# A change to a kernel

A Trainium2 kernel in Tile. Each change is traced through the code before it is run; then its result is given, and at the end why.

## The inputs

From the reference program:

~~~python
D_MODEL = 1024
BATCH = 1
SEQ = 1024
DEPTH = 1
GRID_W = 64
CTX_LEN = 256
N_MIXERS = 2
RMS_EPS = 1e-6
S5_GROUP = 16
S5_GROUPS = D_MODEL // S5_GROUP
S5_STATE = 64
S5_DT_MIN = 1e-3
S5_DT_MAX = 1e-1
SSD_EXPAND = 2
SSD_D_INNER = SSD_EXPAND * D_MODEL
SSD_HEAD_DIM = 64
SSD_HEADS = SSD_D_INNER // SSD_HEAD_DIM
SSD_GROUPS = 8
SSD_STATE = 128
SSD_CONV = 5
SSD_CHUNK = 128
SSD_CONV_CH = SSD_D_INNER + 2 * SSD_GROUPS * SSD_STATE
SSD_PROJ = SSD_D_INNER + SSD_CONV_CH + 2 * SSD_HEADS
SSD_DT_MIN = 1e-3
SSD_DT_MAX = 1e-1
N_EXPERTS = 16
N_EXPERT_GROUPS = 4
EXPERTS_PER_GROUP = N_EXPERTS // N_EXPERT_GROUPS
TOP_K = 2
D_EXPERT = 512
F32 = jnp.float32
kernel_name = 'hybrid_s5_ssd_moe_prefix_dit'
~~~

The reference program's inputs, by name, type and shape:

~~~text
x: float32 [1, 1024, 1024]
c: float32 [1, 1024]
ctx: float32 [1, 256, 1024]
c_ctx: float32 [1024]
mod_w: float32 [1, 1024, 6144]
mod_b: float32 [1, 6144]
norm1_g: float32 [1, 1024]
norm2_g: float32 [1, 1024]
final_g: float32 [1024]
s5_lam_re: float32 [1, 2, 64, 64]
s5_lam_im: float32 [1, 2, 64, 64]
s5_log_dt: float32 [1, 2, 64]
s5_b_re: float32 [1, 64, 64, 16]
s5_b_im: float32 [1, 64, 64, 16]
s5_c_re: float32 [1, 64, 16, 64]
s5_c_im: float32 [1, 64, 16, 64]
s5_d: float32 [1, 1024]
s5_glu_w: float32 [1, 1024, 2048]
s5_glu_b: float32 [1, 2048]
ssd_in_w: float32 [0, 1024, 6208]
ssd_conv_w: float32 [0, 5, 4096]
ssd_conv_b: float32 [0, 4096]
ssd_dt_bias: float32 [0, 2, 32]
ssd_a_log: float32 [0, 2, 32]
ssd_d: float32 [0, 32]
ssd_norm_g: float32 [0, 2048]
ssd_out_w: float32 [0, 2048, 1024]
router_w: float32 [1024, 16]
router_b: float32 [16]
moe_w1: float32 [1, 16, 1024, 512]
moe_w3: float32 [1, 16, 1024, 512]
moe_w2: float32 [1, 16, 512, 1024]
~~~

## The kernel

This version passes the check below. Parts that the changes do not touch are left out, as marked.

~~~python
import math
from contextlib import ExitStack
import concourse.bass as bass
import concourse.tile as tile
from concourse import mybir
from concourse._compat import with_exitstack
F32 = mybir.dt.float32
F16 = mybir.dt.float16
I32 = mybir.dt.int32
AF = mybir.ActivationFunctionType
ALU = mybir.AluOpType
PSUM = bass.MemoryType.PSUM
DRAM = bass.MemoryType.DRAM
P = 128
D = 1024
NG = 64
T = 8
NB = 8
NBATCH = NG // NB
CH = 128
CC = 32
CS = CC + CH
NE = 16
FE = 512
MAGIC = 12582912.0
TWO_PI = 2.0 * math.pi
WS = 64.0
EPS = 1e-6
def _split(v, bits):
    m, e = math.frexp(v)
    s = 2.0 ** bits
    return math.ldexp(round(m * s) / s, e)
@with_exitstack
def hybrid_kernel(ctx, tc, x, xg, ctxs, ctxt, cc, mod_w, mod_b, n1g, n2g, fg, lam_re, lam_im, log_dt,
                  b_ri, c_ri, d_rep, glu_w, glu_b, router_w, router_b, w1, w3, w2, out):
    nc = tc.nc
    V, S, G, PE = nc.vector, nc.scalar, nc.gpsimd, nc.tensor
    def tt(o, a, b, op, eng=None):
        (eng or V).tensor_tensor(out=o, in0=a, in1=b, op=op)
    def ts(o, a, s1, s2, op0, op1=None, eng=None):
        if op1 is None:
            (eng or V).tensor_scalar(o, a, s1, None, op0=op0)
        else:
            (eng or V).tensor_scalar(o, a, s1, s2, op0=op0, op1=op1)
    def stt(o, a, s, b, op0, op1):
        V.scalar_tensor_tensor(out=o, in0=a, scalar=s, in1=b, op0=op0, op1=op1)
    def rsqrt(pool, o, v, n, w, nm):
        it = pool.tile([P, w], I32, tag="rsi", name=f"rsi{nm}")
        a = pool.tile([P, w], F32, tag="rsa", name=f"rsa{nm}")
        ts(it[:n], v.bitcast(I32), 1, None, ALU.arith_shift_right)
        ts(it[:n], it[:n], -1.0, 1597463007.0, ALU.mult, ALU.add)
        y = it[:n].bitcast(F32)
        for i in range(3):
            tt(a[:n], y, y, ALU.mult)
            stt(a[:n], a[:n], -0.5, v, ALU.mult, ALU.mult)
            d = o if i == 2 else y
            stt(d, a[:n], 1.5, y, ALU.add, ALU.mult)
    def bc(ap, dims):
        return bass.AP(tensor=ap.tensor, offset=ap.offset, ap=[list(ap.ap[0])] + dims)
    ctx.enter_context(tc.manual_schedule())
    dr = ctx.enter_context(tc.tile_pool(name="dr", bufs=1, space=DRAM))
    cp = ctx.enter_context(tc.tile_pool(name="cp", bufs=1))
    rawp = ctx.enter_context(tc.tile_pool(name="rawp", bufs=1))
    rawt = [rawp.tile([P, 2048], F32, name=f"raw{i}") for i in range(4)]
    nld = [0]
    def ld(name):
        nld[0] += 1
        return rawt[(nld[0] - 1) % 4]
    ident = cp.tile([P, P], F32, name="ident")
    ii = cp.tile([P, P], I32, name="ii")
    G.iota(ii, pattern=[[1, P]], base=0, channel_multiplier=-1)
    ts(ident, ii, 0.0, None, ALU.is_equal)
    tri = cp.tile([P, P], F16, name="tri")
    ts(tri, ii, 0.0, None, ALU.is_gt)
    ones = cp.tile([P, P], F16, name="ones")
    V.memset(ones, 1.0)
    lst = cp.tile([P, P], I32, name="lst")
    dst = cp.tile([P, P], I32, name="dst")
    nei = cp.tile([P, NE], I32, name="nei")
    nki = cp.tile([P, NE], I32, name="nki")
    jsel = [cp.tile([P, P], F32, name=f"jsel{i}") for i in range(2)]
    modd = dr.tile([2, 6 * D], F32, name="modd")
    TW = D + 2
    tokd = dr.tile([D, TW], F32, name="tokd")
    x1d = dr.tile([D + P, D], F32, name="x1d")
    gstack = ExitStack()
    gtp = gstack.enter_context(tc.tile_pool(name="gtp", bufs=1))
    gT = [gtp.tile([P, NBATCH, 2, 4, CH], F16, name=f"gT{i}") for i in range(2)]
    with ExitStack() as sx:
        mp = sx.enter_context(tc.tile_pool(name="mp", bufs=1))
        px = sx.enter_context(tc.tile_pool(name="px", bufs=4, space=PSUM))
        pm_ = sx.enter_context(tc.tile_pool(name="pm", bufs=1, space=PSUM))
        pz = sx.enter_context(tc.tile_pool(name="pz", bufs=3, space=PSUM))
        def mbank(name):
            return pz.tile([P, 512], F32, tag="m", name=name)
        bb = mp.tile([P, NG, 2, 16], F32, name="bb")
        cr = mp.tile([P, NG, 2, 16], F32, name="cr")
        wg = [mp.tile([P, T, NG], F32, name=f"wg{i}") for i in range(3)]
        wy = [mp.tile([P, T, NG], F32, name=f"wy{i}") for i in range(2)]
        m8 = mp.tile([P, NG], F32, name="m8")
        f8 = mp.tile([P, NG], F32, name="f8")
        gs = mp.tile([P, 4, NG], F32, name="gs")
        rx = mp.tile([P, T], F32, name="rx")
        rc = mp.tile([P, T], F32, name="rc")
        sm = mp.tile([P, P], F32, name="sm")
        dk = mp.tile([P, 16, 16], F32, name="dk")
        dre = mp.tile([P, 16], F32, name="dre")
        em = mp.tile([P, 16], F32, name="em")
        ij = mp.tile([P, CS], F32, name="ij")
        hpi = mp.tile([P, 1], F32, name="hpi")
        sc = mp.tile([P, 8, 2], F32, name="sc")
        ccs = mp.tile([P, 8, 2], F32, name="ccs")
        bpads = [mp.tile([P, 4, 2, 32], F32, name=f"bpad{i}") for i in range(3)]
        def mod_load(part, kb):
            wt = ld(f"mw{part}_{kb}")
            nc.sync.dma_start(wt, mod_w[kb * P:(kb + 1) * P, part * 2048:(part + 1) * 2048])
            return wt
        def mod_mm(part, kb, wt, pm):
            for j in range(4):
                PE.matmul(pm[32 * j:32 * j + 2, :], sc[:, kb, :], wt[:, j * 512:(j + 1) * 512],
                          start=(kb == 0), stop=(kb == 7), tile_position=(0, 32 * j))
        def mod_out(part, pm):
            bt = rawp.tile([P, 512], F32, tag="mb", bufs=1, name=f"mb{part}")
            for j in range(4):
                nc.sync.dma_start(bt[32 * j:32 * j + 2, :],
                                  bass.AP(tensor=mod_b.tensor, offset=mod_b.offset + part * 2048 + j * 512, ap=[[0, 2], [1, 512]]))
            for j in range(4):
                sl = slice(32 * j, 32 * j + 2)
                o0 = part * 2048 + j * 512
                tt(bt[sl, :], pm[sl, :], bt[sl, :], ALU.add)
                nc.sync.dma_start(modd[:, o0:o0 + 512], bt[sl, :])
        with tc.tile_pool(name="dp", bufs=1) as dp:
            cnt = [0]
            def tmp(n=NG):
                cnt[0] += 1
                return dp.tile([P, n], F32, name=f"dt{cnt[0]}")
# ... lines 137 to 141 left out
            br = dp.tile([P, NG, 2, 16], F32, name="br")
# ... lines 143 to 148 left out
            pm0 = pm_.tile([P, 512], F32, tag="pm", name="pm0")
            cw = []
            for kb in range(4):
                cw.append(mod_load(0, kb))
            G.iota(ij, pattern=[[1, CS]], base=0, channel_multiplier=0, allow_small_or_imprecise_dtypes=True)
            for bp in bpads:
                G.memset(bp, 0.0)
            L2H = _split(math.log(2.0), 12)
            L2L = math.log(2.0) - L2H
            def vexp(o, y, n):
                k, r, p, yc = tmp(n), tmp(n), tmp(n), tmp(n)
                ki = dp.tile([P, n], I32, name=f"ki{cnt[0]}")
# ... lines 161 to 191 left out
            ts(k, k, -MAGIC, None, ALU.add)
            tt(f8, f8, k, ALU.subtract)
            h, z, p1, p2, sh, cs = tmp(), tmp(), tmp(), tmp(), tmp(), tmp()
            ts(h, r, 0.5, None, ALU.mult)
# ... lines 196 to 202 left out
            pw = [dp.tile([P, 9, NG], F32, name=f"pw{i}") for i in range(2)]
# ... lines 204 to 215 left out
            def power(lo, n):
# ... lines 217 to 224 left out
                tt(a2, xi, bi_, ALU.mult)
                tt(pw[0][:, lo:lo + n], a1, a2, ALU.subtract)
                tt(a1, xr, bi_, ALU.mult)
                tt(a2, xi, br_, ALU.mult)
# ... lines 229 to 238 left out
            tt(qr, t1, t3, ALU.add)
            tt(qi, t4, t2, ALU.subtract)
            tt(qr, qr, den, ALU.mult)
            tt(qi, qi, den, ALU.mult)
            u1 = dp.tile([P, NG, 16], F32, name="u1")
            u2 = dp.tile([P, NG, 16], F32, name="u2")
            def b16(a):
                return bc(a, [[1, NG], [0, 16]])
            power(2, 1)
            power(3, 2)
            power(5, 4)
            F, B_ = slice(0, 64), slice(64, 128)
            for i in range(2):
                sg = -1.0 if i else 1.0
                S.activation(wg[i][F], pw[i][F, 7::-1], AF.Copy)
                S.activation(wg[i][B_], pw[i][B_, 0:8], AF.Copy)
                S.activation(wy[i][F], pw[i][F, 1:9], AF.Copy, scale=sg)
                S.activation(wy[i][B_], pw[i][B_, 8:0:-1], AF.Copy, scale=sg)
            S.activation(wg[2], wg[1], AF.Copy, scale=-1.0)
            tt(u1, br[:, :, 0], b16(qr), ALU.mult)
            tt(u2, br[:, :, 1], b16(qi), ALU.mult)
            tt(bb[:, :, 0], u1, u2, ALU.subtract)
            tt(u1, br[:, :, 1], b16(qr), ALU.mult)
            tt(u2, br[:, :, 0], b16(qi), ALU.mult)
            tt(bb[:, :, 1], u1, u2, ALU.add)
        V.tensor_copy(sm, ident)
        tt(sm[:, :112], ident[:, :112], ident[:, 16:], ALU.add)
        V.tensor_copy(em, ident[:, 0:16])
        for j in range(1, 4):
            tt(em, em, ident[:, 32 * j:32 * j + 16], ALU.add)
        tt(dk, bc(dre, [[1, 16], [0, 16]]), bc(em, [[0, 16], [1, 16]]), ALU.mult)
        V.memset(hpi, math.pi / 2)
        wk = sx.enter_context(tc.tile_pool(name="wk", bufs=1))
        NQ = NG // 4
        st = {}
        def prep_tables(Q):
            g0 = 4 * Q
            gsl = slice(g0, g0 + 4)
            def b1(a, ri):
                return bc(a[:, g0, ri], [[32, 4], [0, T], [1, 16]])
            def wb(a):
                return bc(a[:, 0, g0:g0 + 1], [[1, 4], [NG, T], [0, 16]])
            pr = [wk.tile([P, 4, T * 16], F32, tag=f"G{i}", name=f"G{Q}_{i}") for i in range(4)]
            for i, (ri, w) in enumerate(((0, 0), (1, 2), (0, 1), (1, 0))):
                tt(pr[i].rearrange("p g (s k) -> p g s k", k=16), b1(bb, ri), wb(wg[w]), ALU.mult, G)
            bp = bpads[Q % 3]
            for d in range(2):
                hs = slice(64 * d, 64 * d + 64)
                G.tensor_copy(bp[hs, :, :, 16 * d:16 * d + 16], bb[hs, gsl])
            ye = wk.tile([P, 4, 2, 10, 16], F32, tag="Y", bufs=3, name=f"Y{Q}")
            ya = wk.tile([P, 4, T, 16], F32, tag="ya", name=f"ya{Q}")
            yb_ = wk.tile([P, 4, T, 16], F32, tag="yb", name=f"yb{Q}")
            for ri in range(2):
                tt(ya, b1(cr, 0), wb(wy[ri]), ALU.mult, G)
                tt(yb_, b1(cr, 1), wb(wy[1 - ri]), ALU.mult, G)
                tt(ye[:, :, ri, 1:9], ya, yb_, ALU.subtract if ri else ALU.add, G)
            st["pr", Q], st["Y", Q], st["bp", Q] = pr, ye, bp
        def prep_gt(Q):
            pr = st.pop(("pr", Q))
            gt = wk.tile([P, 4, 2, P], F32, tag="GT", bufs=3, name=f"GT{Q}")
            for ri in range(2):
                pb = mbank(f"pgt{Q}_{ri}")
                for i in range(4):
                    for a in range(2):
                        PE.matmul(pb[:, i * P:(i + 1) * P], pr[2 * ri + a][:, i], ident, is_transpose=True,
                                  start=(a == 0), stop=(a == 1))
                S.activation(gt[:, :, ri], pb.rearrange("p (g m) -> p g m", g=4), AF.Copy)
            st["GT", Q] = gt
        def prep_k(Q):
            ye, bp = st["Y", Q], st.pop(("bp", Q))
            for ri in range(2):
                S.activation(ye[:, :, ri, 0::9], bc(cr[:, 4 * Q, ri], [[32, 4], [0, 2], [1, 16]]), AF.Copy, scale=-1.0 if ri else 1.0)
            if Q % 2 == 0:
                st["ks"] = wk.tile([P, 2, 160], F32, tag="ks", name=f"ks{Q}")
            ks = st["ks"]
            q = Q % 2
            pk = mbank(f"pk{Q}")
            for j in range(4):
                for ri in range(2):
                    PE.matmul(pk[32 * j:32 * j + 32, :160], bp[:, j, ri], ye[:, j, ri].rearrange("p t k -> p (t k)"),
                              start=(ri == 0), stop=(ri == 1), tile_position=(0, 32 * j))
            S.activation(ks[:, q], pk[:, :160], AF.Copy)
            if q == 0:
                return
            b = Q // 2
            pq = mbank(f"pq{b}")
            pqv = pq[:, :32].rearrange("p (q k) -> p q k", k=16)
            PE.matmul(pqv, sm, ks[:, :, 0:16], start=True, stop=True)
            tt(ks[:, :, 0:16], pqv, dk[:, 2 * b:2 * b + 2], ALU.add)
            Ld = dr.tile([8, 16, 15, 16], F32, name=f"Ld{b}")
            for j in range(4):
                nc.sync.dma_start(Ld[j::4, :, 7:15].rearrange("q k j m -> k q (j m)"), ks[32 * j:32 * j + 16, :, 0:128])
                nc.sync.dma_start(Ld[j::4, :, 0:7].rearrange("q k j m -> k q (j m)"), ks[32 * j + 16:32 * j + 32, :, 32:144])
            mt_ = wk.tile([P, 8, P], F32, tag="M", bufs=2, name=f"M{b}")
            for s in range(T):
                nc.sync.dma_start(mt_[16 * s:16 * s + 16], Ld[:, :, 7 - s:15 - s].rearrange("g k j m -> k g (j m)"))
            st["M", b] = mt_
        def prep_rot(b):
            g0 = 8 * b
            sn = wk.tile([P, 8, CS], F32, tag="sn", bufs=2, name=f"sn{b}")
            co = wk.tile([P, 8, CS], F32, tag="co", bufs=2, name=f"co{b}")
            tt(sn, bc(ij, [[0, 8], [1, CS]]), bc(f8[:, g0:g0 + 1], [[1, 8], [0, CS]]), ALU.mult)
            ts(co, sn, MAGIC, -MAGIC, ALU.add, ALU.add)
            tt(sn, sn, co, ALU.subtract)
            S.activation(co, sn, AF.Abs)
            S.activation(sn, sn, AF.Sin, scale=TWO_PI)
            S.activation(co, co, AF.Sin, scale=-TWO_PI, bias=hpi)
            st["sn", b], st["co", b] = sn, co
        def load_x(Q):
            xq = wk.tile([P, 4, T, 16], F32, tag="xq", bufs=2, name=f"xq{Q}")
            nc.sync.dma_start(xq, xg[:, 4 * Q:4 * Q + 4])
            if Q % 4 == 0:
                cq = wk.tile([P, 4, T, 16], F32, tag="cq", bufs=2, name=f"cq{Q}")
                for j in range(4):
                    nc.sync.dma_start(cq[32 * j:32 * j + 32], ctxt[:, 4 * (Q + j):4 * (Q + j) + 4])
                st["c"] = cq
            st["x", Q] = (xq, st["c"])
        def prep_u(Q):
            g0 = 4 * Q
            xq, cq = st.pop(("x", Q))
            tt(xq, xq, bc(rx, [[0, 4], [1, T], [0, 16]]), ALU.mult)
            if Q % 4 == 0:
                tt(cq, cq, bc(rc, [[0, 4], [1, T], [0, 16]]), ALU.mult)
            j = 32 * (Q % 4)
            pb = mbank(f"pu{Q}")
            pc = mbank(f"pc{Q}")
            for i in range(4):
                PE.transpose(pc[:, i * CC:(i + 1) * CC], cq[j:j + 32, i].rearrange("c s k -> c (s k)"), ident[j:j + 32, j:j + 32])
            for i in range(4):
                PE.transpose(pb[:, i * P:(i + 1) * P], xq[:, i].rearrange("c s k -> c (s k)"), ident)
            uc = wk.tile([P, 4, CC], F32, tag="uc", name=f"uc{Q}")
            S.activation(uc, pc[:, :4 * CC].rearrange("p (g c) -> p g c", c=CC), AF.Copy)
            u = wk.tile([P, 4, CC + CS], F32, tag="U", bufs=3, name=f"U{Q}")
            for i in range(4):
                S.activation(u[:, i, CC:CS], pb[:, i * P:(i + 1) * P], AF.Identity,
                             scale=gs[:, 1, g0 + i:g0 + i + 1], bias=gs[:, 0, g0 + i:g0 + i + 1])
            tt(uc, uc, bc(gs[:, 3, g0:g0 + 1], [[1, 4], [0, CC]]), ALU.mult, G)
            tt(u[:, :, 0:CC], uc, bc(gs[:, 2, g0:g0 + 1], [[1, 4], [0, CC]]), ALU.add, G)
            G.tensor_copy(u[:, :, CS:], u[:, :, 0:CC])
            st["U", Q] = u
        def x_mm(n):
            Q, h = divmod(n, 2)
            gt, u = st["GT", Q], st["U", Q]
            xb = [px.tile([P, 512], F32, tag="x", name=f"xb{n}_{i}") for i in range(2)]
            for i in range(2):
                gl = 2 * h + i
                for ri in range(2):
                    o = xb[i][:, ri * CS:(ri + 1) * CS]
                    PE.matmul(o[0:64], gt[:, gl, ri, 0:64], u[:, gl, 0:CS], start=True, stop=True, tile_position=(0, 0))
                    PE.matmul(o[64:128], gt[:, gl, ri, 64:128], u[:, gl, CS + CC - 1:CC - 1:-1],
                              start=True, stop=True, tile_position=(0, 64))
            st["X", n] = xb
        def chain(n):
            Q, h = divmod(n, 2)
            b, gb = Q // 2, 4 * (Q % 2) + 2 * h
            g = 4 * Q + 2 * h
            xb = st.pop(("X", n))
            sn, co = st["sn", b], st["co", b]
            xv = [b_[:, :2 * CS].rearrange("p (r c) -> p r c", r=2) for b_ in xb]
            r2 = wk.tile([P, 2, 2, CS], F32, tag="r2", name=f"r2_{n}")
            def rb(t, i, lo, w):
                return bc(t[:, gb + i, lo:], [[0, 2], [1, w]])
            for i in range(2):
                tt(r2[:, i], xv[i][:, ::-1], rb(sn, i, 0, CS), ALU.mult)
            for i in range(2):
                tt(xv[i], xv[i], rb(co, i, 0, CS), ALU.mult)
            for ri in range(2):
                for i in range(2):
                    tt(xv[i][:, ri], xv[i][:, ri], r2[:, i, ri], ALU.subtract if ri else ALU.add)
            for ri in range(2):
                for i in range(2):
                    V.tensor_tensor_scan(xv[i][:, ri], bc(m8[:, g + i:g + i + 1], [[0, CS]]), xv[i][:, ri], 0.0,
                                         op0=ALU.mult, op1=ALU.add)
            lo = CC - 1
            sv = [x_[:, :, lo:lo + CH] for x_ in xv]
            r3 = r2
            for i in range(2):
                tt(r3[:, i, :, :CH], sv[i][:, ::-1], rb(sn, i, lo, CH), ALU.mult)
            for i in range(2):
                tt(sv[i], sv[i], rb(co, i, lo, CH), ALU.mult)
            hq = wk.tile([P, 2, 2, CH], F32, tag="hq", bufs=2, name=f"hq{n}")
            for ri in range(2):
                for i in range(2):
                    tt(hq[:, i, ri], sv[i][:, ri], r3[:, i, ri, :CH], ALU.add if ri else ALU.subtract)
            st["hq", n] = hq
        def hcopy(n):
            hq = st.pop(("hq", n))
            hf = wk.tile([P, 2, 2, CH], F32, tag="hf", bufs=2, name=f"hf{n}")
            S.activation(hf[0:64], hq[0:64], AF.Copy)
            S.activation(hf[64:128], hq[64:128, :, :, ::-1], AF.Copy)
            st["hf", n] = hf
        def y_mm(n):
            Q, h = divmod(n, 2)
            b, gb = Q // 2, 4 * (Q % 2) + 2 * h
            hf, u, ye, mt_ = st.pop(("hf", n)), st["U", Q], st["Y", Q], st["M", b]
            yb = mbank(f"y{n}")
            for i in range(2):
                yo = yb[:, i * P:(i + 1) * P]
                PE.matmul(yo, u[:, 2 * h + i, CC:CS], mt_[:, gb + i], start=True, stop=False)
                for ri in range(2):
                    PE.matmul(yo, hf[:, i, ri], ye[:, 2 * h + i, ri, 1:9].rearrange("p t k -> p (t k)"),
                              start=False, stop=(ri == 1))
            if n % 4 == 0:
                st["gx"] = wk.tile([P, T, P], F32, tag="gx", name=f"gx{b}")
            gx = st["gx"]
            S.activation(gx[:, :, gb * 16:(gb + 2) * 16].rearrange("p t (g k) -> p g t k", k=16),
                         yb[:, :256].rearrange("p (g t k) -> p g t k", g=2, t=T), AF.Gelu_apprx_tanh)
        def g_tr(b):
            gx = st["gx"]
            for q in range(2):
                pb = mbank(f"pgx{b}_{q}")
                for i in range(4):
                    PE.transpose(pb[:, i * P:(i + 1) * P], gx[:, 4 * q + i], ident)
                pv = pb.rearrange("p (t c) -> p t c", t=4)
                S.activation(gT[q][:, b, 0], pv, AF.Copy)
                tt(gT[q][:, b, 1], pv, gT[q][:, b, 0], ALU.subtract)
        ss = mp.tile([P, T], F32, name="ssx")
        sc_ = mp.tile([P, T], F32, name="ssc")
        def stat_load(src, n, q):
            xc = ld("")
            nc.scalar.dma_start(xc[:n], src[:, q * 2048:(q + 1) * 2048])
            return xc
        def stat_sq(xc, n, q, acc):
            for i in range(2):
                s = 2 * q + i
                S.activation(xc[:n, i * D:(i + 1) * D], xc[:n, i * D:(i + 1) * D], AF.Square, accum_out=acc[:n, s:s + 1])
        xcs = []
        for q in range(4):
            mod_mm(0, q, cw[q], pm0)
            xcs.append(stat_load(ctxs, CC, q))
        for q in range(4):
            stat_sq(xcs[q], CC, q, sc_)
            cw.append(mod_load(0, 4 + q))
        xcs = []
        for q in range(4):
            mod_mm(0, 4 + q, cw[4 + q], pm0)
            xcs.append(stat_load(x, P, q))
        for q in range(4):
            stat_sq(xcs[q], P, q, ss)
        for n, acc, o, nm in ((CC, sc_, rc, "c"), (P, ss, rx, "x")):
            ts(acc[:n], acc[:n], 1.0 / D, EPS, ALU.mult, ALU.add)
            rsqrt(mp, o[:n], acc[:n], n, T, nm)
        for j in range(1, 4):
            nc.sync.dma_start(rc[32 * j:32 * j + 32], rc[:CC])
        mod_out(0, pm0)
        mt = mp.tile([P, 4, 16], F32, name="mt")
        n1 = mp.tile([P, 16], F32, name="n1")
# ... lines 486 to 489 left out
        load_x(0)
        load_x(1)
        prep_tables(0)
        prep_gt(0)
        prep_k(0)
        prep_rot(0)
        prep_tables(1)
        prep_gt(1)
        prep_k(1)
        for m in range(2):
            stt(mt[:NG, 2 * m + 1, :], mt[:NG, 2 * m + 1, :], 1.0, n1[:NG], ALU.add, ALU.mult)
        mx = wk.tile([NG, 4, T, 16], F32, tag="U", bufs=3, name="mx")
        V.tensor_copy(mx, bc(mt[:NG], [[16, 4], [0, T], [1, 16]]))
        pg = mbank("pg")
        for v in range(4):
            PE.matmul(pg[:, v * NG:(v + 1) * NG], mx[:, v].rearrange("p s k -> p (s k)"), ident[:NG, :NG], start=True, stop=True)
        V.tensor_copy(gs.rearrange("p v g -> p (v g)"), pg[:, :4 * NG])
        prep_u(0)
        prep_u(1)
        x_mm(0)
        pmx = None
        for Q in range(NQ):
            nx = Q + 2
            n = 2 * Q
            if nx < NQ:
                load_x(nx)
                prep_tables(nx)
            if Q < 8:
                if Q % 4 == 0:
                    pmx = pm_.tile([P, 512], F32, tag="pm", name=f"pm{1 + Q // 4}")
                wts_ = [mod_load(1 + Q // 4, 2 * (Q % 4) + i) for i in range(2)]
            chain(n)
            x_mm(n + 1)
            if n > 0:
                hcopy(n - 1)
                y_mm(n - 1)
            if Q % 2 == 0 and Q > 0:
                g_tr(Q // 2 - 1)
            if nx < NQ:
                prep_gt(nx)
            chain(n + 1)
            if nx < NQ:
                prep_k(nx)
                prep_u(nx)
            if Q % 2 == 0 and Q // 2 + 1 < NBATCH:
                prep_rot(Q // 2 + 1)
            if Q < 8:
                for i in range(2):
                    mod_mm(1 + Q // 4, 2 * (Q % 4) + i, wts_[i], pmx)
                if Q % 4 == 3:
                    mod_out(1 + Q // 4, pmx)
            if Q + 1 < NQ:
                x_mm(n + 2)
            hcopy(n)
            y_mm(n)
        hcopy(2 * NQ - 1)
        y_mm(2 * NQ - 1)
        g_tr(NBATCH - 1)
    pieces = [(nm, hf) for nm in ("w1", "w3", "w2") for hf in range(2)]
    srcs = {"w1": (w1, 8), "w3": (w3, 8), "w2": (w2, 4)}
    def load_raw(e, i):
        nm, hf = pieces[i]
        src, kb = srcs[nm]
        k2 = kb // 2
        nc.sync.dma_start(rawt[i].rearrange("p (k f) -> p k f", k=k2),
                          src[e, hf * k2 * P:(hf + 1) * k2 * P].rearrange("(k p) f -> p k f", p=P))
    x1v = x1d[:D].rearrange("(c t) d -> t c d", t=T)
    tokv = tokd[:, :D].rearrange("(c t) d -> t c d", t=T)
    xv_ = x.rearrange("c (t d) -> t c d", t=T)
    with ExitStack() as sx:
        gwp = sx.enter_context(tc.tile_pool(name="gwp", bufs=1))
        gp = sx.enter_context(tc.tile_pool(name="gp", bufs=1))
        gl2 = sx.enter_context(tc.tile_pool(name="gl2", bufs=2))
        pzz = sx.enter_context(tc.tile_pool(name="pzz", bufs=2, space=PSUM))
        pmm = sx.enter_context(tc.tile_pool(name="pmm", bufs=3, space=PSUM))
        pac = sx.enter_context(tc.tile_pool(name="pac", bufs=1, space=PSUM))
        def mbank(name):
            return pmm.tile([P, 512], F32, tag="m", name=name)
# ... lines 568 to 571 left out
        def brow(name, src, off, n=D):
            t_ = gp.tile([P, n], F32, name=name)
            nc.sync.dma_start(t_, bass.AP(tensor=src.tensor, offset=src.offset + off, ap=[[0, P], [1, n]]))
            return t_
        g1r = brow("g1r", modd, 2 * D)
        sh2r = brow("sh2r", modd, 3 * D)
# ... lines 578 to 580 left out
        rbr = gp.tile([P, NE], F32, name="rbr")
        nc.sync.dma_start(rbr, bass.AP(tensor=router_b.tensor, offset=router_b.offset, ap=[[0, P], [1, NE]]))
        rw = gp.tile([P, 8, NE], F32, name="rw")
        nc.sync.dma_start(rw, router_w)
        zr = gp.tile([P, D], F32, name="zr")
# ... lines 586 to 588 left out
        for kb in range(8):
            for i in range(2):
                gw[kb][i] = gwp.tile([P, 2 * D], F16, name=f"gw{kb}_{i}")
            S.activation(gw[kb][0], raws[kb], AF.Copy, scale=WS)
            stt(gw[kb][1], raws[kb], WS, gw[kb][0], ALU.mult, ALU.subtract)
            if kb + 4 < 8:
                raws.append(ld(f"graw{kb + 4}"))
# ... lines 596 to 599 left out
        rt = sx.enter_context(tc.tile_pool(name="rt", bufs=1))
        nt = [0]
        def rtile(shape, dt=F32):
            nt[0] += 1
            return rt.tile([P] + shape, dt, name=f"rt{nt[0]}")
        def red(o, a, op):
            V.tensor_reduce(out=o, in_=a, axis=mybir.AxisListType.X, op=op)
        sall = rtile([T, NE])
        io4 = rtile([4])
        G.iota(io4, pattern=[[1, 4]], base=-4, channel_multiplier=0, allow_small_or_imprecise_dtypes=True)
        jlt = rtile([4, 4])
        G.iota(jlt, pattern=[[1, 4], [-1, 4]], base=0, channel_multiplier=0, allow_small_or_imprecise_dtypes=True)
        ts(jlt, jlt, 0.0, None, ALU.is_gt)
        ebase = rtile([4, 4])
        G.iota(ebase, pattern=[[4 * D, 4], [D, 4]], base=0, channel_multiplier=0, allow_small_or_imprecise_dtypes=True)
        i128 = rtile([P], F16)
        G.iota(i128, pattern=[[1, P]], base=0, channel_multiplier=0, allow_small_or_imprecise_dtypes=True)
        tid = rtile([2, T])
        G.iota(tid, pattern=[[1, 2], [2, T]], base=1, channel_multiplier=2 * T, allow_small_or_imprecise_dtypes=True)
        pcol = rtile([1])
        G.iota(pcol, pattern=[[1, 1]], base=2 * D + 1, channel_multiplier=2, allow_small_or_imprecise_dtypes=True)
        cm = rtile([T + 1, NE], F16)
        V.memset(cm[:, 0], 0.0)
# ... lines 623 to 633 left out
        pls = pac.tile([P, 512], F32, tag="acc", name="plst")
        def route(a, b):
            w = b - a
            r = slice(a, b)
            def v(t_, dims):
                return bc(t_[:, a], dims)
            tt(sel[:, r].rearrange("p t g e -> p t (g e)"), sall[:, r], bc(rbr, [[0, w], [1, NE]]), ALU.add)
            tt(pr[:, r, :, 0:3], sel[:, r, :, 0:3], sel[:, r, :, 1:4], ALU.add)
# ... lines 642 to 662 left out
            for t in range(a, b):
                tt(cm[:, t + 1], cm[:, t], mk[:, t].rearrange("p g e -> p (g e)"), ALU.add)
            pp = mbank(f"ppos{a}")
            ppv = pp[:, :w * NE]
            PE.matmul(ppv, tri, mk[:, r].rearrange("p t g e -> p (t g e)"), start=True, stop=False)
            PE.matmul(ppv, ones, cm[:, r].rearrange("p t e -> p (t e)"), start=False, stop=True)
            red(gsum[:, r], gch[:, r], ALU.add)
            V.memset(ex[:, r, 0], 0.0)
# ... lines 671 to 693 left out
            for t in range(a, b):
                for j in range(2):
                    oh = [rt.tile([P, P], F16, tag=f"oh{i}", bufs=3, name=f"oh{t}_{j}_{i}") for i in range(2)]
                    ts(oh[0], i128, rq[0][:, j, t:t + 1], None, ALU.is_equal)
                    ts(oh[1], i128, rq[1][:, j, t:t + 1], tid[:, j, t:t + 1], ALU.is_equal, ALU.mult)
                    PE.matmul(pls[:, :P], oh[0], oh[1], start=(t == 0 and j == 0), stop=(t == T - 1 and j == 1))
        hold = {}
        def z_mm(t, h):
            zz = pzz.tile([P, 2, 512], F32, tag="z", name=f"z{t}_{h}")
            hold["z", t, h] = zz
            gt = gT[t // 4]
            for kb in range(8):
                for a, w in ((0, 0), (0, 1), (1, 0)):
                    for i in range(2):
                        o = i * D + h * 512
                        PE.matmul(zz[:, i], gt[:, kb, a, t % 4], gw[kb][w][:, o:o + 512],
                                  start=(kb == 0 and a == 0 and w == 0), stop=(kb == 7 and a == 1))
        def z_post(t, h):
            zz = hold.pop(("z", t, h))
            y = hold["y", t]
            hs = slice(h * 512, h * 512 + 512)
            sg = gl2.tile([P, 512], F32, tag="sg", name=f"sg{t}_{h}")
            stt(sg, zz[:, 1], 1.0 / WS, gbr[:, D + h * 512:D + h * 512 + 512], ALU.mult, ALU.add)
            S.activation(sg, sg, AF.Sigmoid)
            tt(y[:, hs], zz[:, 0], gbr[:, hs], ALU.add)
            tt(sg, sg, g1r[:, hs], ALU.mult)
            tt(y[:, hs], y[:, hs], sg, ALU.mult)
            tt(hold["x", t][:, hs], hold["x", t][:, hs], y[:, hs], ALU.add)
        def norm2(t):
            xr, y = hold.pop(("x", t)), hold.pop(("y", t))
            nc.sync.dma_start(x1v[t], xr)
            s1 = gl2.tile([P, 1], F32, tag="s1", name=f"s1_{t}")
            S.activation(y, xr, AF.Square, accum_out=s1)
            ts(s1, s1, 1.0 / D, EPS, ALU.mult, ALU.add)
            s2 = gl2.tile([P, 1], F32, tag="s2", name=f"s2_{t}")
            rsqrt(gl2, s2, s1, P, 1, f"n{t}")
            hn = gl2.tile([P, D], F32, tag="hn", name=f"hn{t}")
# ... lines 731 to 734 left out
        def logits(t):
            hn = hold.pop(("hn", t))
            hT = gl2.tile([P, 8, P], F32, tag="hT", bufs=1, name=f"hT{t}")
# ... lines 738 to 746 left out
            lt = gl2.tile([NE, P], F32, tag="lt", name=f"lt{t}")
# ... lines 748 to 751 left out
        def load_xr(t):
            xr = gl2.tile([P, D], F32, tag="xr", name=f"xr{t}")
            nc.sync.dma_start(xr, xv_[t])
            hold["x", t] = xr
        load_xr(0)
        for t in range(T):
            if t + 1 < T:
                load_xr(t + 1)
            hold["y", t] = gl2.tile([P, D], F32, tag="y", bufs=1, name=f"y{t}")
# ... lines 761 to 792 left out
    with ExitStack() as sx:
        wts = sx.enter_context(tc.tile_pool(name="wts", bufs=1))
        raw2 = sx.enter_context(tc.tile_pool(name="raw2", bufs=1))
        ec = sx.enter_context(tc.tile_pool(name="ec", bufs=1))
        es = sx.enter_context(tc.tile_pool(name="es", bufs=1))
        ew = sx.enter_context(tc.tile_pool(name="ew", bufs=2))
        ps1 = sx.enter_context(tc.tile_pool(name="ps1", bufs=3, space=PSUM))
        psy = sx.enter_context(tc.tile_pool(name="psy", bufs=2, space=PSUM))
        pst = sx.enter_context(tc.tile_pool(name="pst", bufs=2, space=PSUM))
        g2r = ec.tile([P, D], F32, name="g2r")
        nc.sync.dma_start(g2r, bass.AP(tensor=modd.tensor, offset=modd.offset + 5 * D, ap=[[0, P], [1, D]]))
        ts(g2r, g2r, 1.0 / WS, None, ALU.mult)
        for i in range(2):
            rawt.append(raw2.tile([P, 2048], F32, name=f"raw{4 + i}"))
        W = [{nm: [wts.tile([P, srcs[nm][1], 4096 // srcs[nm][1]], F16, name=f"{nm}{i}_{s}") for i in range(2)]
              for nm in ("w1", "w3", "w2")} for s in range(2)]
        TK = [es.tile([P, TW], F32, name=f"tk0_{s}") for s in range(3)]
        TT_ = [[es.tile([P, 8, P], F16, name=f"tT{i}_{s}") for i in range(2)] for s in range(2)]
        def split(e, i, q):
            nm, hf = pieces[i]
            o = hf * 2048 + q * 1024
            hi, lo = [a.rearrange("p k f -> p (k f)")[:, o:o + 1024] for a in W[e % 2][nm]]
            rw_ = rawt[i][:, q * 1024:(q + 1) * 1024]
            S.activation(hi, rw_, AF.Copy, scale=WS)
            stt(lo, rw_, WS, hi, ALU.mult, ALU.subtract)
        def gather(tk, col):
            G.indirect_dma_start(out=tk, out_offset=None, in_=tokd, in_offset=bass.IndirectOffsetOnAxis(ap=col, axis=0))
        def tr(tk, tT, tag):
            for q in range(2):
                pb = pst.tile([P, 512], F32, tag="t", name=f"pt{tag}_{q}")
                for i in range(4):
                    PE.transpose(pb[:, i * P:(i + 1) * P], tk[:, (4 * q + i) * P:(4 * q + i + 1) * P], ident)
                pv = pb.rearrange("p (k c) -> p k c", k=4)
                S.activation(tT[0][:, 4 * q:4 * q + 4], pv, AF.Copy)
                tt(tT[1][:, 4 * q:4 * q + 4], pv, tT[0][:, 4 * q:4 * q + 4], ALU.subtract)
        def s1(e, tT, hh, N, tag, side):
            w = W[e % 2]
            for fb in range(4):
                pb = ps1.tile([P, 512], F32, tag="s1", name=f"s1{tag}_{fb}")
# ... lines 832 to 838 left out
                sl_ = ew.tile([P, P], F32, tag="sl", name=f"sl{tag}_{fb}")
                S.activation(sl_[:, :N], pb[:, :N], AF.Silu, scale=1.0 / WS)
                h32 = ew.tile([P, P], F32, tag="h32", name=f"h32{tag}_{fb}")
# ... lines 842 to 845 left out
        def s2(e, hh, N, tk, dcol, tag):
            w = W[e % 2]["w2"]
            py = [psy.tile([P, 512], F32, tag="y", name=f"py{tag}_{h}") for h in range(2)]
# ... lines 849 to 853 left out
            yt = ew.tile([P, D], F32, tag="yt", name=f"yt{tag}")
# ... lines 855 to 859 left out
        def gsel(tk, jc, N, tag):
            g = [ew.tile([P, 1], F32, tag=f"g{i}", name=f"g{i}{tag}") for i in range(2)]
            tt(g[0][:N], tk[:N, D:D + 1], jc[0], ALU.mult)
            stt(g[1][:N], tk[:N, D + 1:D + 2], jc[1], g[0][:N], ALU.mult, ALU.add)
            return g[1][:N]
        def jcols(c, N):
            return [jsel[i][:N, c:c + 1] for i in range(2)]
        def arm(e, k):
# ... lines 868 to 870 left out
            def side(fb):
                for _ in range(min(per, len(pend))):
                    i, q = pend.pop(0)
                    split(e + 1, i, q)
                    if q == 1 and e + 2 < NE:
                        load_raw(e + 2, i)
# ... lines 877 to 883 left out
            if k > 4:
                tk1 = ew.tile([P, TW], F32, tag="tk1", bufs=1, name=f"tk1_{e}k{k}")
                gather(tk1, lst[:, 8 * e + 1:8 * e + 2])
            N0 = P if k > 4 else 32 * k
            hh = [ew.tile([P, 4, P], F16, tag=f"hh{i}", name=f"hh{i}_{e}k{k}") for i in range(2)]
            s1(e, TT_[e % 2], hh, N0, f"{e}k{k}", side)
            tT1 = None
            if k > 4:
                tT1 = [ew.tile([P, 8, P], F16, tag=f"tU{i}", bufs=1, name=f"tU{i}{e}k{k}") for i in range(2)]
# ... lines 893 to 896 left out
            if k > 4:
                N1 = min(32 * (k - 4), P)
                hh = [ew.tile([P, 4, P], F16, tag=f"hh{i}", name=f"hg{i}_{e}k{k}") for i in range(2)]
# ... lines 900 to 905 left out
            if k == 9:
                n_e = nc.values_load(nei[0:1, e:e + 1], min_val=0, max_val=D)
                with tc.For_i(2 * P, n_e, P) as r0:
                    tg = f"{e}k{k}n"
                    cidx = ew.tile([P, 1], I32, tag="cidx", name=f"cidx{e}")
                    V.tensor_copy(cidx, lst[:, bass.ds(r0 // P + e * 8, 1)])
                    didx = ew.tile([P, 1], I32, tag="didx", name=f"didx{e}")
                    V.tensor_copy(didx, dst[:, bass.ds(r0 // P + e * 8, 1)])
                    jc = [ew.tile([P, 1], F32, tag=f"jc{i}", name=f"jc{i}_{e}") for i in range(2)]
                    for i in range(2):
                        V.tensor_copy(jc[i], jsel[i][:, bass.ds(r0 // P + e * 8, 1)])
                    tk2 = ew.tile([P, TW], F32, tag="tk1", bufs=1, name=f"tk2_{e}")
                    gather(tk2, cidx)
                    tT2 = [ew.tile([P, 8, P], F16, tag=f"tU{i}", bufs=1, name=f"tV{i}{e}") for i in range(2)]
                    tr(tk2, tT2, tg)
                    hh = [ew.tile([P, 4, P], F16, tag=f"hh{i}", name=f"hi{i}_{e}") for i in range(2)]
# ... lines 922 to 939 left out
    with tc.tile_pool(name="fin", bufs=2) as fp, tc.tile_pool(name="finc", bufs=1) as fc:
        fgr = fc.tile([P, D], F32, name="fgr")
        nc.sync.dma_start(fgr, bass.AP(tensor=fg.tensor, offset=fg.offset, ap=[[0, P], [1, D]]))
        ov = out.rearrange("(c t) d -> t c d", t=T)
        for t in range(T):
            x1 = fp.tile([P, D], F32, tag="x1", bufs=6, name=f"x1_{t}")
            nc.sync.dma_start(x1, x1v[t])
            jk = fp.tile([P, D], F32, tag="jk", name=f"jk{t}")
            s1_ = fp.tile([P, 1], F32, tag="s1", name=f"fs{t}")
            S.activation(jk, x1, AF.Square, accum_out=s1_)
            ts(s1_, s1_, 1.0 / D, EPS, ALU.mult, ALU.add)
            s2_ = fp.tile([P, 1], F32, tag="s2", name=f"f2{t}")
# ... lines 952 to 957 left out
    def ri(re, im, pat):
        return np.ascontiguousarray(np.stack([re.transpose(pat), im.transpose(pat)], axis=2))
# ... lines 960 to 985 left out
def kernel(**inputs):
# ... lines 987 to 993 left out
    for name, a in layout(inputs).items():
        arrays[f"in_{name}_dram"] = a
        args.append(nc.dram_tensor(f"in_{name}_dram", a.shape, _mybir.dt.from_np(a.dtype), kind="ExternalInput").ap())
    args.append(nc.dram_tensor("out_0_dram", (D, D), F32, kind="ExternalOutput").ap())
# ... lines 998 to 1002 left out
~~~

## The check

Each version is built for the chip and then run in the instruction-level simulator with its race detector on. The run must end, and the outputs must be finite and agree with the reference within bounds. A version can fail by a data race, a semaphore race, a deadlock, NaN or inf, wrong values, a read of memory that it has not written, or a refusal by the build. The simulator fills memory that was never written with NaN and refuses most reads of bytes that still belong to an earlier tile. Tile gives a tile its slot at its first write; tiles of one tag take their slots in the order in which the code first writes them, while other ready work may be reordered; a deadlock over slots is found when the kernel is built.

## Change 1, to the kernel above

~~~diff
--- before.py
+++ after.py
@@ -90,7 +90,8 @@
         mp = sx.enter_context(tc.tile_pool(name="mp", bufs=1))
         px = sx.enter_context(tc.tile_pool(name="px", bufs=4, space=PSUM))
         pm_ = sx.enter_context(tc.tile_pool(name="pm", bufs=1, space=PSUM))
-        pz = sx.enter_context(tc.tile_pool(name="pz", bufs=3, space=PSUM))
+        pz = sx.enter_context(tc.tile_pool(name="pz", bufs=2, space=PSUM))
+        pyy = sx.enter_context(tc.tile_pool(name="pyy", bufs=1, space=PSUM))
         def mbank(name):
             return pz.tile([P, 512], F32, tag="m", name=name)
         bb = mp.tile([P, NG, 2, 16], F32, name="bb")
@@ -295,7 +296,7 @@
             st["pr", Q], st["Y", Q], st["bp", Q] = pr, ye, bp
         def prep_gt(Q):
             pr = st.pop(("pr", Q))
-            gt = wk.tile([P, 4, 2, P], F32, tag="GT", bufs=3, name=f"GT{Q}")
+            gt = wk.tile([P, 4, 2, P], F32, tag="GT", bufs=2, name=f"GT{Q}")
             for ri in range(2):
                 pb = mbank(f"pgt{Q}_{ri}")
                 for i in range(4):
@@ -308,31 +309,32 @@
             ye, bp = st["Y", Q], st.pop(("bp", Q))
             for ri in range(2):
                 S.activation(ye[:, :, ri, 0::9], bc(cr[:, 4 * Q, ri], [[32, 4], [0, 2], [1, 16]]), AF.Copy, scale=-1.0 if ri else 1.0)
-            if Q % 2 == 0:
-                st["ks"] = wk.tile([P, 2, 160], F32, tag="ks", name=f"ks{Q}")
-            ks = st["ks"]
-            q = Q % 2
+            ks = wk.tile([P, 160], F32, tag="ks", bufs=2, name=f"ks{Q}")
+            st["ks", Q] = ks
             pk = mbank(f"pk{Q}")
-            for j in range(4):
-                for ri in range(2):
+            for ri in range(2):
+                for j in range(4):
                     PE.matmul(pk[32 * j:32 * j + 32, :160], bp[:, j, ri], ye[:, j, ri].rearrange("p t k -> p (t k)"),
                               start=(ri == 0), stop=(ri == 1), tile_position=(0, 32 * j))
-            S.activation(ks[:, q], pk[:, :160], AF.Copy)
-            if q == 0:
-                return
-            b = Q // 2
-            pq = mbank(f"pq{b}")
-            pqv = pq[:, :32].rearrange("p (q k) -> p q k", k=16)
-            PE.matmul(pqv, sm, ks[:, :, 0:16], start=True, stop=True)
-            tt(ks[:, :, 0:16], pqv, dk[:, 2 * b:2 * b + 2], ALU.add)
-            Ld = dr.tile([8, 16, 15, 16], F32, name=f"Ld{b}")
-            for j in range(4):
-                nc.sync.dma_start(Ld[j::4, :, 7:15].rearrange("q k j m -> k q (j m)"), ks[32 * j:32 * j + 16, :, 0:128])
-                nc.sync.dma_start(Ld[j::4, :, 0:7].rearrange("q k j m -> k q (j m)"), ks[32 * j + 16:32 * j + 32, :, 32:144])
-            mt_ = wk.tile([P, 8, P], F32, tag="M", bufs=2, name=f"M{b}")
-            for s in range(T):
-                nc.sync.dma_start(mt_[16 * s:16 * s + 16], Ld[:, :, 7 - s:15 - s].rearrange("g k j m -> k g (j m)"))
-            st["M", b] = mt_
+            S.activation(ks, pk[:, :160], AF.Copy)
+        def prep_k2(Q):
+            ks = st["ks", Q]
+            pq = mbank(f"pq{Q}")
+            st["pq", Q] = pq
+            PE.matmul(pq[:, :16], sm, ks[:, 0:16], start=True, stop=True)
+        def prep_k3(Q):
+            ks, pq = st.pop(("ks", Q)), st.pop(("pq", Q))
+            tt(ks[:, 0:16], pq[:, :16], dk[:, Q], ALU.add)
+            Kd = dr.tile([4, 2, 16, 160], F32, name=f"Kd{Q}")
+            Ld = dr.tile([16, 4, 15, 16], F32, name=f"Ld{Q}")
+            Md = dr.tile([T, 64, P], F32, name=f"Md{Q}")
+            nc.sync.dma_start(Kd.rearrange("j d k m -> (j d k) m"), ks)
+            nc.sync.dma_start(Ld[:, :, 7:15].rearrange("k j t m -> j k (t m)"), Kd[:, 0, :, 0:128])
+            nc.sync.dma_start(Ld[:, :, 0:7].rearrange("k j t m -> j k (t m)"), Kd[:, 1, :, 32:144])
+            nc.sync.dma_start(Md.rearrange("s q m -> q s m"), bass.AP(tensor=Ld.tensor, offset=Ld.offset + 7 * 16, ap=[[240, 64], [-16, T], [1, P]]))
+            mt_ = wk.tile([P, 4, P], F32, tag="M", bufs=4, name=f"M{Q}")
+            nc.sync.dma_start(mt_, Md.rearrange("s (k g) m -> (s k) g m", g=4))
+            st["M", Q] = mt_
         def prep_rot(b):
             g0 = 8 * b
             sn = wk.tile([P, 8, CS], F32, tag="sn", bufs=2, name=f"sn{b}")
@@ -340,10 +342,12 @@
             tt(sn, bc(ij, [[0, 8], [1, CS]]), bc(f8[:, g0:g0 + 1], [[1, 8], [0, CS]]), ALU.mult)
             ts(co, sn, MAGIC, -MAGIC, ALU.add, ALU.add)
             tt(sn, sn, co, ALU.subtract)
+            st["sn", b], st["co", b] = sn, co
+        def prep_rot2(b):
+            sn, co = st["sn", b], st["co", b]
             S.activation(co, sn, AF.Abs)
             S.activation(sn, sn, AF.Sin, scale=TWO_PI)
             S.activation(co, co, AF.Sin, scale=-TWO_PI, bias=hpi)
-            st["sn", b], st["co", b] = sn, co
         def load_x(Q):
             xq = wk.tile([P, 4, T, 16], F32, tag="xq", bufs=2, name=f"xq{Q}")
             nc.sync.dma_start(xq, xg[:, 4 * Q:4 * Q + 4])
@@ -353,13 +357,15 @@
                     nc.sync.dma_start(cq[32 * j:32 * j + 32], ctxt[:, 4 * (Q + j):4 * (Q + j) + 4])
                 st["c"] = cq
             st["x", Q] = (xq, st["c"])
-        def prep_u(Q):
-            g0 = 4 * Q
-            xq, cq = st.pop(("x", Q))
+        def scale_x(Q):
+            xq, cq = st["x", Q]
             tt(xq, xq, bc(rx, [[0, 4], [1, T], [0, 16]]), ALU.mult)
             if Q % 4 == 0:
                 tt(cq, cq, bc(rc, [[0, 4], [1, T], [0, 16]]), ALU.mult)
+        def prep_u(Q):
+            g0 = 4 * Q
             j = 32 * (Q % 4)
+            xq, cq = st.pop(("x", Q))
             pb = mbank(f"pu{Q}")
             pc = mbank(f"pc{Q}")
             for i in range(4):
@@ -430,11 +436,11 @@
         def y_mm(n):
             Q, h = divmod(n, 2)
             b, gb = Q // 2, 4 * (Q % 2) + 2 * h
-            hf, u, ye, mt_ = st.pop(("hf", n)), st["U", Q], st["Y", Q], st["M", b]
-            yb = mbank(f"y{n}")
+            hf, u, ye, mt_ = st.pop(("hf", n)), st["U", Q], st["Y", Q], st["M", Q]
+            yb = pyy.tile([P, 512], F32, tag="y", name=f"y{n}")
             for i in range(2):
                 yo = yb[:, i * P:(i + 1) * P]
-                PE.matmul(yo, u[:, 2 * h + i, CC:CS], mt_[:, gb + i], start=True, stop=False)
+                PE.matmul(yo, u[:, 2 * h + i, CC:CS], mt_[:, 2 * h + i], start=True, stop=False)
                 for ri in range(2):
                     PE.matmul(yo, hf[:, i, ri], ye[:, 2 * h + i, ri, 1:9].rearrange("p t k -> p (t k)"),
                               start=False, stop=(ri == 1))
@@ -451,7 +457,10 @@
                     PE.transpose(pb[:, i * P:(i + 1) * P], gx[:, 4 * q + i], ident)
                 pv = pb.rearrange("p (t c) -> p t c", t=4)
                 S.activation(gT[q][:, b, 0], pv, AF.Copy)
-                tt(gT[q][:, b, 1], pv, gT[q][:, b, 0], ALU.subtract)
+                st["pgx", b, q] = pv
+        def g_lo(b):
+            for q in range(2):
+                tt(gT[q][:, b, 1], st.pop(("pgx", b, q)), gT[q][:, b, 0], ALU.subtract)
         ss = mp.tile([P, T], F32, name="ssx")
         sc_ = mp.tile([P, T], F32, name="ssc")
         def stat_load(src, n, q):
@@ -490,12 +499,16 @@
         load_x(0)
         load_x(1)
         prep_tables(0)
-        prep_gt(0)
-        prep_k(0)
+        prep_tables(1)
         prep_rot(0)
-        prep_tables(1)
-        prep_gt(1)
-        prep_k(1)
+        prep_rot2(0)
+        scale_x(0)
+        scale_x(1)
+        for Q in range(2):
+            prep_gt(Q)
+            prep_k(Q)
+            prep_k2(Q)
+            prep_k3(Q)
         for m in range(2):
             stt(mt[:NG, 2 * m + 1, :], mt[:NG, 2 * m + 1, :], 1.0, n1[:NG], ALU.add, ALU.mult)
         mx = wk.tile([NG, 4, T, 16], F32, tag="U", bufs=3, name="mx")
@@ -508,43 +521,52 @@
         prep_u(1)
         x_mm(0)
         pmx = None
-        for Q in range(NQ):
+        for n in range(2 * NQ + 1):
+            Q, h = divmod(n, 2)
             nx = Q + 2
-            n = 2 * Q
-            if nx < NQ:
+            if h == 0 and nx < NQ:
                 load_x(nx)
                 prep_tables(nx)
-            if Q < 8:
+            if h == 0 and Q < 8:
                 if Q % 4 == 0:
                     pmx = pm_.tile([P, 512], F32, tag="pm", name=f"pm{1 + Q // 4}")
                 wts_ = [mod_load(1 + Q // 4, 2 * (Q % 4) + i) for i in range(2)]
-            chain(n)
-            x_mm(n + 1)
+            if n < 2 * NQ:
+                chain(n)
+            if n + 1 < 2 * NQ:
+                x_mm(n + 1)
             if n > 0:
                 hcopy(n - 1)
+            if h == 0 and Q >= 1 and Q + 1 < NQ:
+                prep_k2(Q + 1)
+            if h == 1 and Q % 2 == 0 and Q // 2 + 1 < NBATCH:
+                prep_rot2(Q // 2 + 1)
+            if n > 0:
                 y_mm(n - 1)
-            if Q % 2 == 0 and Q > 0:
-                g_tr(Q // 2 - 1)
-            if nx < NQ:
-                prep_gt(nx)
-            chain(n + 1)
-            if nx < NQ:
-                prep_k(nx)
-                prep_u(nx)
-            if Q % 2 == 0 and Q // 2 + 1 < NBATCH:
-                prep_rot(Q // 2 + 1)
-            if Q < 8:
-                for i in range(2):
-                    mod_mm(1 + Q // 4, 2 * (Q % 4) + i, wts_[i], pmx)
-                if Q % 4 == 3:
-                    mod_out(1 + Q // 4, pmx)
-            if Q + 1 < NQ:
-                x_mm(n + 2)
-            hcopy(n)
-            y_mm(n)
-        hcopy(2 * NQ - 1)
-        y_mm(2 * NQ - 1)
-        g_tr(NBATCH - 1)
+            if h == 0:
+                if Q >= 1 and Q + 1 < NQ:
+                    prep_k3(Q + 1)
+                if nx < NQ:
+                    scale_x(nx)
+                if Q % 2 == 0 and Q // 2 + 1 < NBATCH:
+                    prep_rot(Q // 2 + 1)
+                if Q % 2 == 0 and Q > 0:
+                    g_tr(Q // 2 - 1)
+                    if n == 2 * NQ:
+                        g_lo(Q // 2 - 1)
+                if nx < NQ:
+                    prep_gt(nx)
+                    prep_u(nx)
+            else:
+                if Q % 2 == 0 and Q > 0:
+                    g_lo(Q // 2 - 1)
+                if nx < NQ:
+                    prep_k(nx)
+                if Q < 8:
+                    for i in range(2):
+                        mod_mm(1 + Q // 4, 2 * (Q % 4) + i, wts_[i], pmx)
+                    if Q % 4 == 3:
+                        mod_out(1 + Q // 4, pmx)
     pieces = [(nm, hf) for nm in ("w1", "w3", "w2") for hf in range(2)]
     srcs = {"w1": (w1, 8), "w3": (w3, 8), "w2": (w2, 4)}
     def load_raw(e, i):
~~~

### Trace

1. Hunks in order.
- PSUM pools: `pz` 3 to 2 bufs, new `pyy` with 1.
- `prep_gt`: tag `GT` 3 to 2.
- `prep_k` is split. `ks` becomes [P,160] with bufs 2 and the matmul loops swap. `prep_k2` does the `sm` matmul. `prep_k3` adds `dk` and goes through DRAM tiles `Kd`, `Ld`, `Md` into `mt_` [P,4,P] with bufs 4.
- `prep_rot` is split into V and S halves; `prep_u` loses its scaling to `scale_x`.
- `y_mm` takes bank `pyy` and `mt_[:, 2*h+i]`; `g_tr` leaves its subtraction to `g_lo`.
- Prologue reordered; the loop now runs over n = 0..32.

2. Space. PSUM: px 4 + pm 1 + pz 2 + pyy 1 = 8 banks, the whole memory. SBUF per partition: GT falls by 4096 bytes, `ks` stays 1280 (2·640 against 1·1280), M stays 8192 (4·2048 against 2·4096). Nothing grows.

3. Does the swapped loop in `prep_k` break accumulation? Four groups are open at once, at partitions 0, 32, 64 and 96 of one bank. The Trainium skill's PSUM page says a starting matmul clears bits only in the quadrants it writes, and groups in different quadrants are independent. Each output is 32 partitions, so ri=1 adds onto its own ri=0. All use row tile 0.

4. `prep_k2` and `prep_k3` arithmetic. `sm` gives row m = ks[m] + ks[m+16]. Rows 32j..32j+15 therefore hold forward plus backward lag 0. Output [P,16] meets `dk[:, Q]` [P,16], formerly `dk[:, 2b+q]` with 2b+q = Q. The backward rows get junk in columns 0:16, but `Kd[:, 1, :, 32:144]` skips those columns.

5. DRAM route shapes. `Kd` as (j d k) is 4·2·16 = 128 rows by 160, matching `ks`. `Ld[:, :, 7:15]` viewed j k (t m) is [4,16,128], against `Kd[:,0,:,0:128]` [4,16,128]. The other part is [4,16,112] against columns 32:144, 112 wide. All 15 lags are written. A row q = 4k+j of `Ld` is 15·16 = 240 elements. The hand-built source starts at 112 and steps -16: s=0 reads 112..239, s=7 reads 0..127. Both stay in the row. `Md` [8,64,128] viewed q s m is [64,8,128], matching.

6. Final load: `Md` strides are s 8192 and k 512, and 16·512 = 8192, so (s k) merges to 128 rows. `mt_[16s+k, g]` is then lag window 7-s of group g in Q. The old tile held the same in `mt_[16s+k, 4(Q%2)+g]`, and `y_mm` now indexes 2h+i. The values agree. The last dimension is contiguous, and the tile is an SBUF destination with partitions in dim 0.

7. Are the five DMAs ordered? The DMA page says same-queue DMAs are not ordered without a completion wait. Each hop writes a tile from `dr` and the next reads it, so the dependency tracker must see it. The raw AP names `Ld.tensor`, as the `modd` reads name theirs. Its step is negative, as in the tracked SBUF slice `u[:, gl, CS + CC - 1:CC - 1:-1]`. Printed lines give no missing edge; whether the builder treats the DRAM form equally is a remaining risk.

8. Coverage of k stages. `prep_k(nx)` at h=1 of Q makes 2..15; `prep_k2(Q+1)` and `prep_k3(Q+1)` at h=0 for Q=1..14 take 2..15. For Q=1, ks2 was made at n=1 and is consumed at n=2. M2 is first read by y_mm(4) at n=5. M15 is made at n=28 and first read by y_mm(30) at n=31. Four M slots exceed what is live. `pq` is held in the code only across `y_mm`, which now uses `pyy`, so it forms no cycle with a `pz` user.

9. Does the prologue deadlock on tag `G0`..`G3`, one slot each? `prep_tables(1)` writes G1_i before `prep_gt(0)` appears in the code, so GpSimd waits for PE to read G0_i. `prep_gt(0)` needs only `prep_tables(0)`, `ident`, and a bank. S first has `prep_rot2(0)`, fed by V's `prep_rot(0)`. V's `scale_x` needs rx, rc and loads. None needs GpSimd's blocked work. The wait resolves, and Y has the same forward wait: `prep_tables(Q+2)` needs the Y slot freed by y_mm(2Q-1), later in the same trip.

10. Do the held `pgx` banks deadlock? At n=4 (Q=2): chain(4), x_mm(5), hcopy(3), y_mm(3), then `g_tr(0)` fills both `pz` banks. `prep_gt(4)` on PE needs a bank freed by `g_lo(0)`, which V reaches after chain(5) at n=5. chain(5) reads banks from x_mm(5), already ahead of `prep_gt(4)` on PE. Its hq slot was freed by hcopy(3), ahead of the blocked S copies. V work between is `chain`, with `prep_k3`, `scale_x(4)` and `prep_rot(2)` before `g_tr`. The uc/U arithmetic is on GpSimd and S. So V reaches `g_lo(0)` with nothing behind the block. The cost is a stall, and no cycle forms.

11. Banks elsewhere: `prep_u` holds pc and pb together, exactly two, and earlier `pgt` banks drain through S copies already issued. `y{n}` in the single `pyy` bank waits for the previous Gelu, ahead on S. px: x_mm(n+1) takes the pair released by chain(n-1).

12. GT with two slots: at n=2Q, x_mm(2Q+1) precedes `prep_gt(Q+2)` and is GT{Q}'s last reader. GT{Q+1} stays in the other slot, and x_mm(2Q+2) at the next trip reads it. U with three slots: `prep_u(Q+2)` replaces U{Q-1} after y_mm(2Q-1), its last reader; `mx` holds the slot that U2 inherits.

13. Scaling and rotation. `scale_x(nx)` follows `load_x(nx)` and precedes `prep_u(nx)`. cq is scaled once, at Q%4==0: for 4 at n=4, before its users 4..7. `prep_rot(b+1)` at n=4b precedes `prep_rot2(b+1)` at n=4b+1. First chain use is n=4b+4. The sn slot of b-1 had its last read in chain(4b-1).

14. `gx` and ends. y_mm(4b) first executes at n=4b+1, after `g_tr(b-1)` at n=4b. `g_lo` uses only saved banks and gT. At n=32, Q=16: hcopy(31), y_mm(31), `g_tr(7)`, `g_lo(7)`; every other branch is guarded. All gT halves are written for b=0..7. `wts_` and `pmx` set at h=0 are used at h=1; `mod_out` at Q=3 precedes the Q=4 bank.

15. Weighing: no fault follows from the printed lines. Riskiest is the negative-step raw read of `Ld`, closed for bounds by `Ld.offset + 7 * 16` with 240-element rows. Next is the `pgx` hold, closed because `x_mm(n + 1)` is issued before `g_tr`. The forecast is that the version passes.

Verdict before the run: it passes the check (chance of passing: 80 in 100).

### Result

The version passed the check.

## Why change 1 passed

A near version was refused by the build:

~~~text
ValueError: I-527: neuron-cc cannot compile the DMA traced at kernel.py:334. Its source access pattern on Ld0_522 is [[-16, 8], [240, 64], [1, 128]] ([step, count] in elements, after Bass reshaped it to match the other side), starting at element 112. Dim 0 has a step of -16, and only a later dim may step backwards through DRAM. Issue one DMA for each step of dim 0, or copy in forward order and reorder afterwards (a matmul with a flipped identity reverses the partitions of finite values).
  line 1022, in kernel: r = _run(nc, [arrays], core_ids=[0])
~~~

From that version to this one:

~~~diff
--- before.py
+++ after.py
@@ -332,5 +332,5 @@
             nc.sync.dma_start(Ld[:, :, 7:15].rearrange("k j t m -> j k (t m)"), Kd[:, 0, :, 0:128])
             nc.sync.dma_start(Ld[:, :, 0:7].rearrange("k j t m -> j k (t m)"), Kd[:, 1, :, 32:144])
-            nc.sync.dma_start(Md, bass.AP(tensor=Ld.tensor, offset=Ld.offset + 7 * 16, ap=[[-16, T], [240, 64], [1, P]]))
+            nc.sync.dma_start(Md.rearrange("s q m -> q s m"), bass.AP(tensor=Ld.tensor, offset=Ld.offset + 7 * 16, ap=[[240, 64], [-16, T], [1, P]]))
             mt_ = wk.tile([P, 4, P], F32, tag="M", bufs=4, name=f"M{Q}")
             nc.sync.dma_start(mt_, Md.rearrange("s (k g) m -> (s k) g m", g=4))
~~~

The change could most easily have broken at the skewed read of `Ld` in `prep_k3`, which walks backwards through DRAM. The line that keeps it right is `ap=[[240, 64], [-16, T], [1, P]]` with `Md.rearrange("s q m -> q s m")` as destination: dim 0 steps forward by 240 and the step of -16 stands in a later dim.

The near version wrote `Md` whole from `ap=[[-16, T], [240, 64], [1, P]]`. Its message prints the source as `[[-16, 8], [240, 64], [1, 128]]`, starting at element 112, and says that "only a later dim may step backwards through DRAM". That rule comes from the message. Both forms move the same elements to the same places, since row q and shift s are exchanged on both sides. So only the dim order decides.

The data are right as well. Row q = 4k+j starts at 240q; s=0 reads elements 112 to 239 of it and s=7 reads 0 to 127. The last load puts shift s, index k on partition 16s+k, which `mt_[:, 2 * h + i]` expects. In PSUM, 4 + 1 + 2 + 1 banks make 8, and the two banks held for `g_lo` are released after `chain(n)`, whose input `x_mm` was issued before `g_tr`.

On a chip. No chip run of this version is shown, and a pass in the simulator leaves that open.

The trace in hindsight. The forecast was right. Steps 5 to 7 decided it; step 7 noted the negative step and left the DRAM form as a doubt, while step 15 closed it for bounds only. The dim-order rule was not reached. The pass settles that doubt for this form.

Step 2, "Nothing grows", is true of SBUF: `ks` goes from one slot of 2·160·4 = 1280 bytes to two of 640, unchanged, and M is also unchanged at 8192; GT falls by 4096. Step 11, "px: x_mm(n+1) takes the pair released by chain(n-1)", agrees with four slots and two tiles per call. Step 7 rested partly on a guess about tracking of the raw read, which the race-free run supports in the simulator only.

To carry over. When a change adds a hand-built DRAM access pattern with a negative step, check which dim carries it: the build refuses it in dim 0 and, as the message puts it, "only a later dim may step backwards through DRAM"; here it took the step of -16 in the middle dim, with a last dim of step 1. Check also that the destination is permuted the same way.
